# A change to a kernel

A Trainium2 kernel in raw Bass. Each change is traced through the code before it is run; then its result is given, and at the end why.

## The inputs

From the reference program:

~~~python
D_MODEL = 1024
BATCH = 1
SEQ = 2048
DEPTH = 1
N_MIXERS = 2
NORM_EPS = 1e-6
GLA_HEADS = 4
GLA_DK = D_MODEL // 2
GLA_DV = D_MODEL
GLA_DK_HEAD = GLA_DK // GLA_HEADS
GLA_DV_HEAD = GLA_DV // GLA_HEADS
GLA_RANK = 16
GLA_TAU = 16.0
GLA_CHUNK = 64
GLA_IN = 2 * GLA_DK + GLA_DV + GLA_RANK + GLA_DV
DSW_HEADS = 16
DSW_HEAD_DIM = D_MODEL // DSW_HEADS
DSW_WIDTH = DSW_HEADS * DSW_HEAD_DIM
DSW_GROUPS = ((128, 1), (512, 4), (2048, 16))
N_GROUPS = len(DSW_GROUPS)
DSW_IN = N_GROUPS * 3 * DSW_WIDTH + DSW_WIDTH
REL_BUCKETS = 32
REL_MAX_DIST = 2048
CTX_LEN = 256
GRID_W = 64
D_MIX = D_MODEL
D_ATTN = D_MIX // 2
D_CONV = D_MIX - D_ATTN
HEAD_DIM = 64
N_Q_HEADS = D_ATTN // HEAD_DIM
N_KV_HEADS = 2
GROUP = N_Q_HEADS // N_KV_HEADS
ROPE_AXIS_DIM = HEAD_DIM // 2
ROPE_THETA = 10000.0
Q_BLOCK = 128
CONV_WIDTH = 31
CONV_PAD = (CONV_WIDTH - 1) // 2
EPS = 1e-6
Q_LO, Q_HI = 0, D_ATTN
K_LO, K_HI = Q_HI, Q_HI + N_KV_HEADS * HEAD_DIM
D_IN = ZC_HI
def setup_inputs(seed=0):
    out = dict(first_inputs(seed))
    for name, value in second_inputs(seed + 1).items():
        if name != "x":
            out[name + "_2"] = value
    return out
def setup_inputs(seed=0):
    import zlib
    import numpy as np
    out = dict(_drawn_inputs(seed))
    spreads = {}
    factors = {'ctx_2': 8.0,
     'b_mod_2': 4.063,
     'norm_w_2': 3.521,
     'q_norm_w_2': 8.0,
     'k_norm_w_2': 8.0,
     'conv_b_2': 8.0,
     'conv_ln_w_2': 4.416,
     'conv_ln_b_2': 8.0,
     'b_pw_2': 8.0}
    for name, (base, spread) in spreads.items():
        noise = np.random.default_rng([zlib.crc32(name.encode()), seed]).standard_normal(out[name].shape)
        drawn = base * np.exp(spread * noise) if base else spread * noise
        out[name] = __import__('jax').numpy.asarray(drawn.astype(out[name].dtype))
    for name, factor in factors.items():
        out[name] = (out[name] * factor).astype(out[name].dtype)
    return out
~~~

## The kernel

This version passes the check below. Parts that the changes do not touch are left out, as marked.

~~~python
from contextlib import ExitStack
import numpy as np
import concourse.bass as bass
from concourse import mybir
F32 = mybir.dt.float32
F32R = mybir.dt.float32r
U32 = mybir.dt.uint32
ALU = mybir.AluOpType
ACT = mybir.ActivationFunctionType
AX_X = mybir.AxisListType.X
ds = bass.ds
P = 128
SEQ, D = 2048, 1024
KT = D // P
TB = 512
NB = SEQ // TB
NT = TB // P
EPS = 1e-6
UP = 1
GLA_H, GLA_DK, GLA_DV, RANK, CHUNK = 4, 128, 256, 16, 64
# ... lines 21 to 23 left out
COL_Q, COL_K, COL_V, COL_ZA, COL_A, COL_G, COL_ZC = 0, 512, 640, 768, 1280, 1792, 2304
IN2_COLS = ([c for i in range(4) for c in (COL_A + P * i, COL_G + P * i)] + [COL_Q + P * i for i in range(4)] + [COL_K, COL_V]
            + [COL_ZA + P * i for i in range(4)] + [COL_ZC + P * i for i in range(4)])
VROWS = {}
# ... lines 28 to 30 left out
        VROWS[name] = (at, n)
# ... lines 32 to 39 left out
def pools(nc, ctx, phase):
    def sb(name, shape, dt=F32):
        return ctx.enter_context(nc.sbuf_tensor(f"{phase}_{name}", shape, dt))
    def ps(name, shape, dt=F32):
        return ctx.enter_context(nc.psum_tensor(f"{phase}_{name}", shape, dt))
    made = []
    starters = (nc.sync, nc.scalar, nc.vector, nc.gpsimd, nc.tensor)
    def sem(name):
        made.append(nc.alloc_semaphore(f"{phase}_{name}"))
        starters[len(made) % len(starters)].sem_inc(made[-1], UP)
        return made[-1]
    ctx.callback(lambda: clear(nc, made))
    return sb, ps, sem
def modulation(nc, d, keep):
    with ExitStack() as ctx:
        sb, ps, sem = pools(nc, ctx, "mod")
        SLOTS, WC = 4, 512
# ... lines 57 to 63 left out
        bank = [ps(f"bank{i}", [2, WC]) for i in range(2)]
# ... lines 65 to 72 left out
        cols, modv, gains, ident = keep["cols"], keep["modv"], keep["gains"], keep["ident"]
# ... lines 74 to 77 left out
        with nc.Block() as block:
            @block.sync
            def _(sp):
                for n in range(2 * NS):
                    w = d["ada_w"] if n < NS else d["w_mod_2"]
                    if n >= SLOTS:
                        sp.wait_ge(slab_used, UP + n - SLOTS + 1)
                    sp.dma_start(wslab[n % SLOTS][:], w.rearrange("(k p) n -> p k n", p=P)[:, :, WC * (n % NS):WC * (n % NS + 1)]
                                 ).then_inc(slab_landed[n % SLOTS], 16)
            @block.scalar
            def _(act):
                act.dma_start(ident[:], d["ident"]).then_inc(consts_landed, 16)
                act.wait_ge(rows_clear, UP + 1)
                for name, (at, n) in VROWS.items():
                    if name in ("q_norm_w_2", "k_norm_w_2"):
                        for half in range(2):
                            act.dma_start(vrows[at:at + 1, 64 * half:64 * half + 64],
                                          d[name].rearrange("(r c) -> r c", r=1)).then_inc(rows_landed, 16)
                    else:
                        act.dma_start(vrows[at:at + n, :], d[name].rearrange("(r c) -> r c", c=P)).then_inc(rows_landed, 16)
                act.wait_ge(cols_copied, UP + 1)
                act.activation(ctan[:], cols[:, 0:24], ACT.Tanh, scale=0.5).then_inc(tanh_made, 1)
                for n in range(2 * NS):
                    m = n // NS
                    act.wait_ge(slab_used, UP + n + 1)
                    act.activation(rows[m][:, WC * (n % NS):WC * (n % NS + 1)], bank[n % 2][0:1 + m, :], ACT.Copy).then_inc(row_copied, 1)
            @block.tensor
            def _(pe):
                pe.wait_ge(consts_landed, UP + 16)
                pe.wait_ge(rows_landed, UP + 16 * (len(VROWS) + 2))
                pe.transpose(ps_cols[:], vrows[:], ident[:]).then_inc(cols_made, 1)
                pe.wait_ge(silu_made, UP + 1)
                def turn_rows(m, out):
                    pe.wait_ge(row_copied, UP + NS * (m + 1))
                    for j in range(3 * KT):
                        pe.transpose(out[:, j:j + 1] if m == 0 else out[:, j, :], rows[m][:, P * j:P * (j + 1)], ident[0:1 + m, 0:1 + m])
                for n in range(2 * NS):
                    m = n // NS
                    pe.wait_ge(slab_landed[n % SLOTS], UP + 16 * (n // SLOTS) + 16)
                    if n >= 2:
                        pe.wait_ge(row_copied, UP + n - 1)
                    for k in range(KT):
                        lhs = csil[:, k:k + 1] if m == 0 else csil[:].rearrange("p (v k) -> p k v", k=8)[:, k, 1:3]
                        last = pe.matmul(bank[n % 2][0:1 + m, :], lhs, wslab[n % SLOTS][:, k, :], start=(k == 0), stop=(k == KT - 1))
                    last.then_inc(slab_used, 1)
                    if n == NS:
                        turn_rows(0, ps_mod1)
                turn_rows(1, ps_mod2)
                pe.drain().then_inc(mods_made, 1)
            @block.vector
            def _(dve):
                dve.memset(vrows[:], 0.0).then_inc(rows_clear, 1)
                dve.wait_ge(cols_made, UP + 1)
                dve.tensor_copy(cols[:], ps_cols[:]).then_inc(cols_copied, 1)
                dve.wait_ge(tanh_made, UP + 1)
                dve.wait_ge(cols_copied, UP + 1)
                dve.scalar_tensor_tensor(csil[:], ctan[:], 1.0, cols[:, 0:24], ALU.add, ALU.mult).then_inc(mod_step, 1)
                dve.wait_ge(mod_step, UP + 1)
                dve.tensor_scalar(csil[:], csil[:], 0.5, None, ALU.mult).then_inc(silu_made, 1)
                dve.wait_ge(mods_made, UP + 1)
                dve.tensor_tensor(modv[:, 0, :], ps_mod1[:], col("ada_b"), ALU.add).then_inc(mod_step, 1)
                for v in range(2):
                    dve.tensor_tensor(modv[:, 1 + v, :], ps_mod2[:, :, v], col("b_mod_2"), ALU.add).then_inc(mod_step, 1)
                dve.wait_ge(mod_step, UP + 4)
                for v, w in enumerate(("norm_g", "norm_w_2", "norm_w_2")):
                    dve.scalar_tensor_tensor(gains[:, v, :], modv[:, v, 8:16], 1.0, col(w), ALU.add, ALU.mult).then_inc(mod_step, 1)
                dve.tensor_scalar(keep["half_gn"][:], col("gla_norm_g"), 0.5, None, ALU.mult).then_inc(mod_step, 1)
                dve.wait_ge(mod_step, UP + 8)
def newton_rsqrt(dve, y, v, t, step, n):
    dve.tensor_tensor(t, v, y, ALU.mult).then_inc(step, 1)
    dve.wait_ge(step, UP + n + 1)
    dve.scalar_tensor_tensor(t, t, -0.5, y, ALU.mult, ALU.mult).then_inc(step, 1)
    dve.wait_ge(step, UP + n + 2)
    dve.scalar_tensor_tensor(y, t, 1.5, y, ALU.add, ALU.mult).then_inc(step, 2)
# ... lines 152 to 159 left out
def gla_block(nc, d, keep):
# ... lines 161 to 169 left out
    with ExitStack() as ctx:
        sb, ps, sem = pools(nc, ctx, "gla")
        cols, modv, gains, ident = keep["cols"], keep["modv"], keep["gains"], keep["ident"]
# ... lines 173 to 187 left out
        w_hi = [sb(f"w_hi{s}", [P, KT, P], F32R) for s in range(3)]
        w_lo = [sb(f"w_lo{s}", [P, KT, P], F32R) for s in range(3)]
        w2_hi, w2_lo = sb("w2_hi", [P, KT, P], F32R), sb("w2_lo", [P, KT, P], F32R)
# ... lines 191 to 199 left out
        on = sb("on", [P, D])
# ... lines 201 to 217 left out
        x_landed, sq_sum, ms, rs_step, xn = (
            sem(n) for n in ("x_landed", "sq_sum", "ms", "rs_step", "xn"))
        xt, hf, h_hi, h_lo = sem("xt"), sem("hf"), sem("h_hi"), sem("h_lo")
        w_landed = [sem(f"w_landed{s}") for s in range(2)]
        pair_landed = [sem(f"pair_landed{s}") for s in range(3)]
# ... lines 223 to 227 left out
        vt, v_copied = sem("vt"), sem("v_copied")
# ... lines 229 to 234 left out
        xr_landed, xr_t, xr_copied, x1, sq, sq_added, sqs = (
# ... lines 236 to 245 left out
        with nc.Block() as block:
            @block.sync
            def _(sp):
# ... lines 249 to 253 left out
                def load_raw(n):
                    g, col0 = n // 4, P * (n % 4)
# ... lines 256 to 263 left out
                def load_pair(n):
                    j = n % NW
                    sp.wait_ge(proj, UP + n - 2)
                    if n < NW + 3:
                        sp.wait_ge(w_kept[n % 3], UP + 32 * (n // 3))
                    if n < 2 * NW:
                        sp.wait_ge(w_kept[j % 3], UP + 32 * (j // 3 + 1))
                    for part, tile in (("w1_hi", w_hi[n % 3]), ("w1_lo", w_lo[n % 3])):
                        sp.dma_start(tile[:].rearrange("p k n -> p (k n)").bitcast(F32), d[part][j]).then_inc(pair_landed[n % 3], 16)
# ... lines 273 to 281 left out
                    for part, tile in (("w2_hi", w2_hi), ("w2_lo", w2_lo)):
# ... lines 283 to 320 left out
            def _(pool):
# ... lines 322 to 360 left out
            def _(pe):
                def gemm(group, s, banks=G, first_wait=None, between=None):
                    m = group * 4 + s
                    hi, lo = w_hi[m % 3], w_lo[m % 3]
# ... lines 365 to 507 left out
            def _(act):
# ... lines 509 to 521 left out
                def squares_of_x(b, landed):
                    act.wait_ge(x_landed, UP + landed)
                    for t in range(NT):
                        if t:
                            act.wait_ge(sq_sum, UP + b * 4 + t)
                        act.activation(O[:].rearrange("p a b -> p (a b)"), xtok[:, t, :], ACT.Square,
                                       accum_out=xst[:, 0, t:t + 1]).then_inc(sq_sum, 1)
                def shift_x(b, chunks):
                    act.wait_ge(qs_dve, UP + b * 8)
                    act.wait_ge(qs_pool, UP + b * 8)
                    for c in chunks:
                        act.wait_ge(xt, UP + b * 8 + c + 1)
                        act.activation(turned_x(c), XB[c % 2][:], ACT.Identity, bias=modv[:, 0, c:c + 1],
                                       scale=gains[:, 0, c:c + 1]).then_inc(hf, 1)
# ... lines 536 to 563 left out
                for b in range(0, NB):
                    act.wait_ge(glr_done, UP + b + 1)
                    act.activation(glr_t[:], T[0][0:RANK, :], ACT.Copy).then_inc(glr_copied, 1)
                    for j in range(8):
# ... lines 568 to 570 left out
                        act.activation(qk[:, j // 4, j % 4, :], G[j % 2][:], ACT.Copy,
                                       scale=float(GLA_DK) ** -0.5 if j < 4 else 1.0).then_inc(proj_out, 1)
# ... lines 573 to 657 left out
            def _(dve):
# ... lines 659 to 703 left out
                for b in range(0, NB):
# ... lines 705 to 761 left out
                    def rest_of_y(c):
                        dve.wait_ge(y_hi, UP + b * 8 + c + 1)
                        dve.tensor_tensor(a_lo[:, c, :], xr[:, c, :], a_hi[:, c, :].bitcast(F32), ALU.subtract).then_inc(y_lo, 1)
# ... lines 765 to 769 left out
                    def add_squares(c):
                        dve.wait_ge(sq, UP + b * 8 + c + 1)
# ... lines 772 to 775 left out
                        dve.tensor_tensor(eb[:, 3, :], tmp[:, 0, :] if c == 1 else eb[:, 3, :], tmp[:, c % 2, :], ALU.add).then_inc(sq_added, 1)
                    def add_x(c):
                        dve.wait_ge(proj, UP + b * NW + NPROJ + c + 1)
                        dve.wait_ge(xr_copied, UP + b * 8 + c + 1)
                        dve.scalar_tensor_tensor(o_t[:, c, :], G[c % 2][:], modv[:, 0, 16 + c:17 + c], tmp[:, 2 + c % 2, :],
                                                 ALU.mult, ALU.add).then_inc(x1, 1)
# ... lines 782 to 793 left out
                dve.wait_ge(h1, UP + 8 * NB)
HD, NQH, NKV = 64, 8, 2
KEYS, CTX = SEQ + 256, 256
# ... lines 797 to 909 stand in the diff
    NCH = 4
    NTAP = NCH * TAPS
    TAPS_OF_TURN = [8] * 4 + [8] + [7] * 6 + [4, 5, 5, 2, 4, 4, 3, 3, 4, 4, 4]
    CARRIED = sum(TAPS_OF_TURN[:4])
    assert sum(TAPS_OF_TURN) == NTAP and sum(TAPS_OF_TURN[4:8]) <= NTAP // 2
    with ExitStack() as ctx:
        sb, ps, sem = pools(nc, ctx, "proj")
        cols, modv, gains, ident = keep["cols"], keep["modv"], keep["gains"], keep["ident"]
        u_hi = [sb(f"u_hi{i}", [P, KT, TB], F32R) for i in range(2)]
        u_lo = [sb(f"u_lo{i}", [P, KT, TB], F32R) for i in range(2)]
        hbuf = sb("hbuf", [P, KT, TB])
        w_hi = [sb(f"w_hi{s}", [P, KT, P], F32R) for s in range(RING)]
        w_lo = [sb(f"w_lo{s}", [P, KT, P], F32R) for s in range(RING)]
        UB = 2 * LAG
        conv_in = sb("conv_in", [P, NCH, UB + SEQ + PAD])
        CW = TB + LAG
        conv_acc = sb("conv_acc", [P, NCH, CW])
# ... lines 927 to 930 left out
        qraw = sb("qraw", [P, 6, TB])
        conv_rows = qraw[0:TAPS, 4, :]
# ... lines 933 to 936 left out
        G = [ps(f"bank_g{i}", [P, TB]) for i in range(2)]
        BN, BS, BR, BV, BQ = (ps(n, [P, TB]) for n in ("bank_n", "bank_s", "bank_r", "bank_v", "bank_q"))
        consts, cleared, conv_w_turned, conv_w_done = (sem(n) for n in ("consts", "cleared", "conv_w_turned", "conv_w_done"))
        pair_landed = [sem(f"pair_landed{s}") for s in range(RING)]
# ... lines 941 to 947 left out
        vt, v_out, v_stored, z_done = (sem(n) for n in ("vt", "v_out", "v_stored", "z_done"))
        z_stored = [sem(f"z_stored{i}") for i in range(2)]
        zout = sb("zout", [P, 2, TB])
        vraw = qraw[:, 5, :]
        vout = vraw.rearrange("p (t i) -> p t i", t=NT)
        hms, hrs, ht = sb("hms", [P, TB]), sb("hrs", [P, TB]), sb("ht", [P, TB])
        hsquare = (ht, hms)
# ... lines 955 to 960 stand in the diff
        def add_h(eng, b, k):
            eng.wait_ge(hsq, UP + b * KT + k + 1)
            if k > 1:
                eng.wait_ge(hadded, UP + b * (KT - 1) + k - 1)
            eng.tensor_tensor(hrs[:], hsquare[0][:] if k == 1 else hrs[:], hsquare[k % 2][:], ALU.add).then_inc(hadded, 1)
        def window(b):
            return CW if b == NB - 1 else TB
        nc.all_engine_barrier()
# ... lines 969 to 979 stand in the diff
                        sp.dma_start(dst[:], d[src][:, ds(b * TB, TB)]).then_inc(cs_landed, 16)
                    for j in range(NW):
                        if j == 4 and b:
                            sp.wait_ge(taps, UP + b * NTAP)
                            sp.dma_start(conv_y[:, 2:4, ds(b * TB, TB)], conv_acc[:, 2:4, 0:TB]).then_inc(conv_stored[1], 16)
                        if j == 17:
                            sp.wait_ge(taps, UP + b * NTAP + NTAP // 2)
                            sp.dma_start(conv_y[:, 0:2, ds((b + 1) * TB, window(b))], conv_acc[:, 0:2, 0:window(b)]).then_inc(conv_stored[0], 16)
# ... lines 988 to 990 left out
                        if j == 16:
                            sp.wait_ge(v_out, UP + b + 1)
                            sp.dma_start(vtok[:, ds(b * NT + CTX // P, NT), :], vout).then_inc(v_stored, 16)
                        if j >= 14:
# ... lines 995 to 997 left out
                            sp.dma_start(dst, zout[:, i % 2, :]).then_inc(z_stored[i % 2], 16)
                        if j >= 18:
                            for i in ((j - 18,) if j < NW - 1 else (3, 4)):
                                sp.wait_ge(q_done, UP + b * 5 + i + 1)
                                dst = (d["qt"][P * i:P * (i + 1), ds(b * TB, TB)] if i < 4 else
                                       d["kt"][:, ds(b * TB + CTX, TB)])
                                sp.dma_start(dst, qraw[:, i, :]).then_inc(q_stored, 16)
                sp.wait_ge(taps, UP + NB * NTAP)
                sp.dma_start(conv_y[:, 2:4, NB * TB:NB * TB + CW], conv_acc[:, 2:4, :]).then_inc(conv_stored[1], 16)
                for p in range(NCH // 2):
                    sp.wait_ge(conv_stored[p], UP + 16 * NB)
                sp.wait_ge(q_stored, UP + 16 * 5 * NB)
                sp.wait_ge(v_stored, UP + 16 * NB)
# ... lines 1011 to 1016 stand in the diff
                pool.memset(conv_in[:, :, 0:UB], 0.0).then_inc(cleared, 1)
                pool.memset(conv_in[:, :, UB + SEQ:UB + SEQ + PAD], 0.0).then_inc(cleared, 1)
                for b in range(NB):
                    for j in range(NW):
                        if 4 <= j < 4 + KT // 2 and b + 1 < NB:
                            if j == 4:
                                pool.wait_ge(u_done, UP + b * KT + KT)
                            for k in range(max(2 * (j - 4), 1), 2 * (j - 4) + 2):
                                add_h(pool, b + 1, k)
                        if 17 <= j < 22:
                            i = j - 17
                            if i == 0:
                                pool.wait_ge(cs_landed, UP + b * 32 + 32)
                            pool.wait_ge(q_rot, UP + b * 5 + i + 1)
                            pool.tensor_tensor(qraw[:, i, :], qraw[:, i, :], cos[:], ALU.mult).then_inc(q_cos, 1)
                            pool.wait_ge(q_sin, UP + b * 5 + i + 1)
                            pool.wait_ge(q_cos, UP + b * 5 + i + 1)
                            pool.tensor_tensor(qraw[:, i, :], qraw[:, i, :], qsin[:, i % 2, :], ALU.add).then_inc(q_done, 1)
            @block.tensor
            def _(pe):
                pe.wait_ge(consts, UP + 80)
                for c in range(4):
                    last = pe.transpose(BS[:, TAPS * c:TAPS * (c + 1)], conv_rows[:, P * c:P * (c + 1)], ident[0:TAPS, 0:TAPS])
                last.then_inc(conv_w_turned, 1)
                def sum_h(b):
# ... lines 1042 to 1053 stand in the diff
                                pe.wait_ge(u_done, UP + b * 8 + k + 1)
                            for n, (w, a) in enumerate(((hi, u_hi), (hi, u_lo), (lo, u_hi))):
                                last = pe.matmul(G[j % 2][:], w[:, k, :], a[half][:, k, :], start=(k == 0 and n == 0),
                                                 stop=(k == KT - 1 and n == 2))
                        last.then_inc(proj, 1)
                        if 9 <= j < 14:
# ... lines 1060 to 1063 left out
                            pe.matmul(BS[0:NHD, :], head_sum[:, i, :], qsq[:], start=(i == 0), stop=(i == 4)).then_inc(q_sum, 1)
                        if 15 <= j < 20:
# ... lines 1066 to 1068 left out
                            pe.matmul(BQ[:], head_spread[:, i, :], qrs[:], start=True, stop=True).then_inc(q_spread, 1)
                        if 16 <= j < 21:
                            i = j - 16
                            pe.wait_ge(q_n, UP + b * 5 + i + 1)
                            pe.wait_ge(q_sin, UP + b * 5 + i)
                            pe.matmul(BR[:], rot_t[:], qraw[:, i, :], start=True, stop=True).then_inc(q_rot, 1)
# ... lines 1075 to 1085 stand in the diff
                        turn(b, j)
            @block.scalar
            def _(act):
                def square_h(b, k):
                    if k >= 2:
                        act.wait_ge(hadded, UP + b * (KT - 1) + max(k - 2, 1))
                    act.activation(hsquare[k % 2][:], hbuf[:, k, :], ACT.Square).then_inc(hsq, 1)
                def rsqrt_h(b):
                    act.wait_ge(nms, UP + b + 1)
                    act.activation(hrs[:], hms[:], ACT.Ln).then_inc(nln, 1)
                    act.wait_ge(nln, UP + b + 1)
                    act.activation(hrs[:], hrs[:], ACT.Exp, scale=-0.5).then_inc(nrs0, 1)
                def load_pair(n):
# ... lines 1099 to 1109 stand in the diff
                    act.activation(u_hi[b % 2][:, k, :], hbuf[:, k, :], ACT.Identity, bias=modv[:, 1, k:k + 1]).then_inc(u_done_hi, 1)
                act.wait_ge(conv_w_turned, UP + 1)
                act.activation(conv_w[:].rearrange("p c k -> p (c k)"), BS[:, 0:4 * TAPS], ACT.Copy, scale=0.5).then_inc(conv_w_done, 1)
                act.wait_ge(conv_w_done, UP + 1)
                act.activation(spare[:], conv_w[:, 0, 0:1], ACT.Copy).then_inc(evac, 1)
# ... lines 1115 to 1122 stand in the diff
                            act.wait_ge(q_ln, UP + b + 1)
                            act.activation(qrs[:], qrs[:], ACT.Exp, scale=-0.5).then_inc(q_rs0, 1)
                        if 12 <= j < 12 + KT and b + 1 < NB:
# ... lines 1126 to 1133 left out
                        if b * NW + j + RING < NB * NW:
                            load_pair(b * NW + j + RING)
                        if j < 8:
# ... lines 1137 to 1140 left out
                            if j % 2 == 0:
                                act.activation(ga[:, j // 2 % 2, :], G[0][:], ACT.Copy).then_inc(evac, 1)
                            else:
                                act.activation(gt[:, j // 2 % 2, :], G[1][:], ACT.Tanh, scale=0.5).then_inc(evac, 1)
                        elif j < 13:
# ... lines 1146 to 1151 left out
                            act.activation(qsq[:], G[j % 2][:], ACT.Square).then_inc(q_sq, 1)
                            act.activation(qraw[:, i, :], G[j % 2][:], ACT.Copy).then_inc(evac, 1)
                        elif j == 13:
                            act.wait_ge(v_stored, UP + b * 16)
                            act.activation(vraw, G[j % 2][:], ACT.Copy).then_inc(evac, 1)
                        else:
# ... lines 1158 to 1162 left out
                            act.activation(ga[:, i % 2, :], G[j % 2][:], ACT.Copy).then_inc(zraw, 1)
                            act.activation(gt[:, i % 2, :], G[j % 2][:], ACT.Tanh, scale=0.5).then_inc(evac, 1)
                        if j == 9 and b + 1 < NB:
                            rsqrt_h(b + 1)
                        if j == 16:
                            act.wait_ge(vt, UP + b + 1)
                            act.activation(vout, BV[:].rearrange("p (t i) -> p t i", t=NT), ACT.Copy).then_inc(v_out, 1)
            @block.vector
            def _(dve):
                def mean_h(b):
                    dve.wait_ge(nsum, UP + b + 1)
                    dve.tensor_scalar(hms[:], BN[:], 1.0 / D, EPS, ALU.mult, ALU.add).then_inc(nms, 1)
                def rs_h(b):
                    dve.wait_ge(nrs0, UP + b + 1)
                    newton_rsqrt(dve, hrs[:], hms[:], ht[:], nstep, b * 4)
                    dve.wait_ge(nstep, UP + b * 4 + 4)
                def scale_h(b, k):
                    dve.scalar_tensor_tensor(hbuf[:, k, :], hbuf[:, k, :], gains[:, 1, k:k + 1], hrs[:], ALU.mult, ALU.mult).then_inc(hm, 1)
                def rest_u(b, k):
                    dve.wait_ge(u_done_hi, UP + b * 8 + k + 1)
                    dve.scalar_tensor_tensor(u_lo[b % 2][:, k, :], hbuf[:, k, :], modv[:, 1, k:k + 1], u_hi[b % 2][:, k, :].bitcast(F32),
                                             ALU.add, ALU.subtract).then_inc(u_done, 1)
                def tap(b, m):
                    c, k = m // (2 * TAPS) * 2 + m % 2, m % (2 * TAPS) // 2
                    src = conv_in[:, c, ds(b * TB + (UB - LAG - PAD + k), window(b))]
                    acc = conv_acc[:, c, 0:window(b)]
                    if k == 0:
                        dve.tensor_scalar(acc, src, conv_w[:, c, 0:1], None, ALU.mult).then_inc(taps, 1)
                    else:
# ... lines 1192 to 1199 stand in the diff
                    scale_h(0, k)
                    if k:
                        rest_u(0, k - 1)
# ... lines 1203 to 1205 left out
                for b in range(NB):
                    for j in range(NW):
                        if j < 8 and j % 2:
# ... lines 1209 to 1214 stand in the diff
                            dve.wait_ge(q_step, UP + b * 4 + 1)
                            dve.scalar_tensor_tensor(qt[:], qt[:], -0.5, qrs[:], ALU.mult, ALU.mult).then_inc(q_step, 1)
                            dve.wait_ge(q_step, UP + b * 4 + 2)
                            dve.scalar_tensor_tensor(qrs[:], qt[:], 1.5, qrs[:], ALU.add, ALU.mult).then_inc(q_step, 2)
                        if 16 <= j < 21:
                            i = j - 16
                            dve.wait_ge(q_spread, UP + b * 5 + i + 1)
                            at = at_qw if i < 4 else at_kw
                            dve.scalar_tensor_tensor(qraw[:, i, :], qraw[:, i, :], cols[:, at:at + 1], BQ[:], ALU.mult, ALU.mult).then_inc(q_n, 1)
                        if 17 <= j < 22:
# ... lines 1225 to 1232 left out
                            dve.tensor_tensor(qsin[:, i % 2, :], BR[:], sin[:], ALU.mult).then_inc(q_sin, 1)
# ... lines 1234 to 1241 left out
                        if j >= 14:
# ... lines 1243 to 1246 left out
                            dve.scalar_tensor_tensor(zout[:, i % 2, :], gt[:, i % 2, :], 1.0, ga[:, i % 2, :], ALU.add, ALU.mult).then_inc(z_done, 1)
# ... lines 1248 to 1250 left out
                        done = sum(TAPS_OF_TURN[:j])
# ... lines 1252 to 1261 left out
def attention(nc, d, keep):
# ... lines 1263 to 1275 left out
    with ExitStack() as ctx:
        sb, ps, sem = pools(nc, ctx, "att")
        ident = keep["ident"]
# ... lines 1279 to 1297 left out
        (v_landed, ones_landed, k_hi_done, k_lo_done, cleared, ones_row) = (
            sem(n) for n in ("v_landed", "ones_landed", "k_hi_done", "k_lo_done", "cleared", "ones_row"))
# ... lines 1300 to 1327 left out
        with nc.Block() as block:
            @block.sync
            def _(sp):
# ... lines 1331 to 1367 left out
            def _(pool):
                pool.memset(mz[:], 0.0).then_inc(cleared, 1)
                for g in range(NKV):
                    pool.wait_ge(k_hi_done, UP + g + 1)
                    pool.tensor_tensor(k_b[g][0:HD, :], k_raw[g][0:HD, :], k_a[g][0:HD, :].bitcast(F32), ALU.subtract).then_inc(k_lo_done, 1)
                def body(i, s, g, before, after):
                    need(pool, den_sum, i - 1)
                    for j in range(1, POOL_ADDS + 1):
                        pool.wait_ge(p_done, UP + i * NKT + 2 * j + 2)
                        if j > 1:
                            pool.wait_ge(den_pool, UP + i * POOL_ADDS + j - 1)
                        pool.tensor_tensor(den[s][:], pair(0) if j == 1 else den[s][:], pair(j), ALU.add).then_inc(den_pool, 1)
                steps(pool, body)
            @block.tensor
            def _(pe):
# ... lines 1383 to 1456 left out
            def _(act):
# ... lines 1458 to 1502 left out
            def _(dve):
# ... lines 1504 to 1573 left out
def output(nc, d, keep):
    NC = 4
    TILES = NC + KT
    with ExitStack() as ctx:
        sb, ps, sem = pools(nc, ctx, "out")
        cols, modv, ident = keep["cols"], keep["modv"], keep["ident"]
# ... lines 1580 to 1590 left out
        sq = sb("sq", [P, TB])
# ... lines 1592 to 1600 left out
        BM, BV = ps("bank_m", [P, TB]), ps("bank_v", [P, TB])
        w_landed = [sem(f"w_landed{i}") for i in range(4)]
        loads_begun = sem("loads_begun")
        ones_landed, w_hi_done, w_lo_done, lnb_done = (sem(n) for n in ("ones_landed", "w_hi_done", "w_lo_done", "lnb_done"))
# ... lines 1605 to 1611 left out
        stored = [sem(f"stored{i}") for i in range(2)]
# ... lines 1613 to 1618 left out
        with nc.Block() as block:
            @block.sync
            def _(sp):
# ... lines 1622 to 1664 left out
            def _(pool):
                for n in range(2, NWT):
                    pool.wait_ge(w_hi_done, UP + n + 1)
                    pool.tensor_tensor(wo_lo[:, n - 2, :], w_raw[n % 4], wo_hi[:, n - 2, :].bitcast(F32), ALU.subtract).then_inc(w_lo_done, 1)
            @block.tensor
            def _(pe):
# ... lines 1671 to 1714 left out
            def _(act):
# ... lines 1716 to 1746 left out
                def round_w(n):
                    act.wait_ge(w_landed[n % 4], UP + 16 * (n // 4) + 16)
                    if n < 2:
                        act.activation(wp_hi[:, 2 * n:2 * n + 2, :], w_raw[n % 4].rearrange("p (k n) -> p k n", k=2), ACT.Copy,
                                       scale=0.5).then_inc(w_hi_done, 1)
# ... lines 1752 to 1784 left out
            def _(dve):
# ... lines 1786 to 1841 left out
                with dve.Fori(0, NB) as b:
# ... lines 1843 to 1849 left out
                    for j in range(NC):
                        dve.wait_ge(prod, UP + TILES * b + j + 1)
                        dve.scalar_tensor_tensor(z[:, NC + j, :], G[j % 2][:], col("b_pw_2", j), z[:, NC + j, :], ALU.add, ALU.mult).then_inc(gated, 1)
# ... lines 1853 to 1855 left out
                    for c in range(KT):
                        dve.wait_ge(prod, UP + TILES * b + NC + c + 1)
                        dve.scalar_tensor_tensor(h1[:, c, :], G[c % 2][:], half_gate[:, c:c + 1], h1[:, c, :], ALU.mult, ALU.add).then_inc(x_out, 1)
# ... lines 1859 to 1868 left out
                        if c == 6:
                            rest_y(b + 1)
SCRATCH = {"h1t": (D, SEQ), "qt": (512, SEQ), "kt": (P, KEYS), "vtok": (KEYS, P), "za": (512, SEQ), "zc": (512, SEQ),
# ... lines 1872 to 1878 stand in the diff
                "cols": ctx.enter_context(nc.sbuf_tensor("cols", [P, P], F32)),
                "modv": ctx.enter_context(nc.sbuf_tensor("modv", [P, 3, 24], F32)),
                "gains": ctx.enter_context(nc.sbuf_tensor("gains", [P, 3, 8], F32)),
                "half_gn": ctx.enter_context(nc.sbuf_tensor("half_gn", [P, 2], F32))}
        for phase in phases:
            phase(nc, d, keep)
def shape_constants():
# ... lines 1886 to 1896 left out
    place = np.where((i % HD < 32)[:, None], (t // 64)[None, :], (t % 64)[None, :]).astype(np.float32)
    angle = place * freqs[i % 16][:, None].astype(np.float32)
    n = np.arange(5)
    head_of = 2 * n[None, :] + (i // HD)[:, None]
    head_sum = (head_of[:, :, None] == np.arange(10)[None, None, :]).astype(np.float32) / np.float32(HD)
    head_spread = (np.arange(10)[:, None, None] == head_of.T[None, :, :]).astype(np.float32)
    head_ones = (i[:, None] // HD == i[None, :] // HD).astype(np.float32)
    return {"ident": np.eye(P, dtype=np.float32), "sel": sel, "reset": reset, "ones": np.ones((P, P), np.float32),
            "rot_t": rot, "head_ones": head_ones, "head_sum": head_sum, "head_spread": head_spread, "cos": np.cos(angle), "sin": np.sin(angle)}
_INS = ["x", "ctx_2", "c", "c_2", "c_ctx_2", "ada_w", "ada_b", "norm_g", "gla_w_in", "gla_w_alpha", "gla_b_alpha", "gla_norm_g",
        "gla_w_out", "final_g", "w_mod_2", "b_mod_2", "norm_w_2", "w_in_2", "q_norm_w_2", "k_norm_w_2", "conv_w_2", "conv_b_2",
# ... lines 1908 to 1928 left out
~~~

## The check

Each version is built for the chip and then run in the instruction-level simulator with its race detector on. The run must end, and the outputs must be finite and agree with the reference within bounds. A version can fail by a data race, a semaphore race, a deadlock, NaN or inf, wrong values, a read of memory that it has not written, or a refusal by the build. The simulator fills memory that was never written with NaN and refuses most reads of bytes that still belong to an earlier tile.

## Change 1, to the kernel above

~~~diff
--- before.py
+++ after.py
@@ -797,113 +797,6 @@
 TAPS, PAD = 31, 15
 LAG = 16
 CONV_AT = TB + LAG
-def context_keys(nc, d, keep):
-    NC = CTX // P
-    with ExitStack() as ctx:
-        sb, ps, sem = pools(nc, ctx, "ctx")
-        cols, modv, gains, ident = keep["cols"], keep["modv"], keep["gains"], keep["ident"]
-        xc = sb("xc", [P, NC, D])
-        w = sb("w", [P, KT, 2 * P])
-        w_hi, w_lo = sb("w_hi", [P, KT, 2 * P], F32R), sb("w_lo", [P, KT, 2 * P], F32R)
-        u = sb("u", [P, KT, CTX])
-        u_hi, u_lo = sb("u_hi", [P, KT, CTX], F32R), sb("u_lo", [P, KT, CTX], F32R)
-        st = sb("st", [P, 4, NC])
-        junk = sb("junk", [P, NC, D])
-        head_ones = sb("head_ones", [P, P])
-        kraw, ksq, kms, krs, kt = (sb(n, [P, CTX]) for n in ("kraw", "ksq", "kms", "krs", "kt"))
-        vraw, vout = sb("vraw", [P, CTX]), sb("vout", [P, NC, P])
-        XT = [ps(f"bank_xt{i}", [P, 512]) for i in range(2)]
-        BK, BV, BS, BT = (ps(n, [P, 512]) for n in ("bank_k", "bank_v", "bank_s", "bank_t"))
-        landed, w_landed, ones_landed = sem("landed"), sem("w_landed"), sem("ones_landed")
-        sq, ms, ln, rs0, step, xn, xt, um, hi, lo = (sem(n) for n in ("sq", "ms", "ln", "rs0", "step", "xn", "xt", "um", "hi", "lo"))
-        whi, wlo, k_done, v_done, k_read, v_read, ssum, kstep, k_out, vt, v_out, stored = (
-            sem(n) for n in ("whi", "wlo", "k_done", "v_done", "k_read", "v_read", "ssum", "kstep", "k_out", "vt", "v_out", "stored"))
-        at_kw = VROWS["k_norm_w_2"][0]
-        nc.all_engine_barrier()
-        with nc.Block() as block:
-            @block.sync
-            def _(sp):
-                sp.dma_start(xc[:], d["ctx_2"].rearrange("(t p) n -> p t n", p=P)).then_inc(landed, 16)
-                sp.dma_start(w[:], d["w_in_2"].rearrange("(k p) n -> p k n", p=P)[:, :, COL_K:COL_ZA]).then_inc(w_landed, 16)
-                sp.dma_start(head_ones[:], d["head_ones"]).then_inc(ones_landed, 16)
-                sp.wait_ge(k_out, UP + 1)
-                sp.dma_start(d["kt"][:, 0:CTX], kraw[:]).then_inc(stored, 16)
-                sp.wait_ge(v_out, UP + 1)
-                sp.dma_start(d["vtok"].rearrange("(t p) n -> p t n", p=P)[:, 0:NC, :], vout[:]).then_inc(stored, 16)
-                sp.wait_ge(stored, UP + 32)
-            @block.scalar
-            def _(act):
-                act.wait_ge(landed, UP + 16)
-                for t in range(NC):
-                    act.activation(junk[:, t, :], xc[:, t, :], ACT.Square, accum_out=st[:, 0, t:t + 1]).then_inc(sq, 1)
-                act.wait_ge(w_landed, UP + 16)
-                act.activation(w_hi[:], w[:], ACT.Copy).then_inc(whi, 1)
-                act.wait_ge(ms, UP + 1)
-                act.activation(st[:, 2, :], st[:, 1, :], ACT.Ln).then_inc(ln, 1)
-                act.wait_ge(ln, UP + 1)
-                act.activation(st[:, 2, :], st[:, 2, :], ACT.Exp, scale=-0.5).then_inc(rs0, 1)
-                for c in range(KT):
-                    act.wait_ge(xt, UP + c + 1)
-                    act.activation(u[:, c, :], XT[c % 2][:, 0:CTX], ACT.Identity, bias=modv[:, 2, c:c + 1],
-                                   scale=gains[:, 2, c:c + 1]).then_inc(um, 1)
-                act.wait_ge(k_done, UP + 1)
-                act.activation(ksq[:], BK[:, 0:CTX], ACT.Square).then_inc(k_read, 1)
-                act.activation(kraw[:], BK[:, 0:CTX], ACT.Copy).then_inc(k_read, 1)
-                act.wait_ge(v_done, UP + 1)
-                act.activation(vraw[:], BV[:, 0:CTX], ACT.Copy).then_inc(v_read, 1)
-                act.wait_ge(kstep, UP + 1)
-                act.activation(krs[:], kms[:], ACT.Ln).then_inc(ln, 1)
-                act.wait_ge(ln, UP + 2)
-                act.activation(krs[:], krs[:], ACT.Exp, scale=-0.5).then_inc(rs0, 1)
-                act.wait_ge(vt, UP + 1)
-                act.activation(vout[:], BT[:, 0:CTX].rearrange("p (t i) -> p t i", t=NC), ACT.Copy).then_inc(v_out, 1)
-            @block.vector
-            def _(dve):
-                dve.wait_ge(sq, UP + NC)
-                dve.tensor_scalar(st[:, 1, :], st[:, 0, :], 1.0 / D, EPS, ALU.mult, ALU.add).then_inc(ms, 1)
-                dve.wait_ge(whi, UP + 1)
-                dve.tensor_tensor(w_lo[:], w[:], w_hi[:].bitcast(F32), ALU.subtract).then_inc(wlo, 1)
-                dve.wait_ge(rs0, UP + 1)
-                newton_rsqrt(dve, st[:, 2, :], st[:, 1, :], st[:, 3, :], step, 0)
-                dve.wait_ge(step, UP + 4)
-                for t in range(NC):
-                    dve.tensor_scalar(xc[:, t, :], xc[:, t, :], st[:, 2, t:t + 1], None, ALU.mult).then_inc(xn, 1)
-                for c in range(KT):
-                    dve.wait_ge(um, UP + c + 1)
-                    dve.tensor_copy(u_hi[:, c, :], u[:, c, :]).then_inc(hi, 1)
-                    dve.wait_ge(hi, UP + c + 1)
-                    dve.tensor_tensor(u_lo[:, c, :], u[:, c, :], u_hi[:, c, :].bitcast(F32), ALU.subtract).then_inc(lo, 1)
-                dve.wait_ge(ssum, UP + 1)
-                dve.tensor_scalar(kms[:], BS[:, 0:CTX], 1.0 / HD, EPS, ALU.mult, ALU.add).then_inc(kstep, 1)
-                dve.wait_ge(rs0, UP + 2)
-                newton_rsqrt(dve, krs[:], kms[:], kt[:], step, 4)
-                dve.wait_ge(step, UP + 8)
-                dve.wait_ge(k_read, UP + 2)
-                dve.scalar_tensor_tensor(kraw[:], kraw[:], cols[:, at_kw:at_kw + 1], krs[:], ALU.mult, ALU.mult).then_inc(k_out, 1)
-            @block.tensor
-            def _(pe):
-                pe.wait_ge(xn, UP + NC)
-                for c in range(KT):
-                    if c >= 2:
-                        pe.wait_ge(um, UP + c - 1)
-                    for t in range(NC):
-                        last = pe.transpose(XT[c % 2][:, P * t:P * (t + 1)], xc[:, t, P * c:P * (c + 1)], ident[:])
-                    last.then_inc(xt, 1)
-                pe.wait_ge(wlo, UP + 1)
-                for bank, done, col0 in ((BK, k_done, 0), (BV, v_done, P)):
-                    for k in range(KT):
-                        pe.wait_ge(lo, UP + k + 1)
-                        for n, (a, b) in enumerate(((w_hi, u_hi), (w_hi, u_lo), (w_lo, u_hi))):
-                            last = pe.matmul(bank[:, 0:CTX], a[:, k, col0:col0 + P], b[:, k, :], start=(k == 0 and n == 0),
-                                             stop=(k == KT - 1 and n == 2))
-                    last.then_inc(done, 1)
-                pe.wait_ge(ones_landed, UP + 16)
-                pe.wait_ge(k_read, UP + 1)
-                pe.matmul(BS[:, 0:CTX], head_ones[:], ksq[:], start=True, stop=True).then_inc(ssum, 1)
-                pe.wait_ge(v_read, UP + 1)
-                for t in range(NC):
-                    last = pe.transpose(BT[:, P * t:P * (t + 1)], vraw[:, P * t:P * (t + 1)], ident[:])
-                last.then_inc(vt, 1)
 def projections(nc, d, keep):
     NW = 22
     RING = 4
@@ -955,6 +848,24 @@
         spare = sb("spare", [P, 1])
         qsin = sb("qsin", [P, 2, TB])
         zraw = sem("zraw")
+        NC = CTX // P
+        CTX_TILES = (12, 13)
+        x_ctx = conv_acc[:].rearrange("p c n -> p (c n)")[:, 0:NC * D].rearrange("p (t n) -> p t n", t=NC)
+        u_ctx = qsin
+        u_ctx_hi, u_ctx_lo = u_hi[1][:, :, 0:CTX], u_lo[1][:, :, 0:CTX]
+        k_ctx, k_sq = qraw[:, 0, 0:CTX], qraw[:, 0, CTX:2 * CTX]
+        k_ms, k_rs = qraw[:, 1, 0:CTX], qraw[:, 1, CTX:2 * CTX]
+        k_t, v_ctx = qraw[:, 2, 0:CTX], qraw[:, 2, CTX:2 * CTX]
+        v_ctx_out = qraw[:, 3, 0:CTX].rearrange("p (t i) -> p t i", t=NC)
+        head_ones = sb("head_ones", [P, P])
+        x_st = sb("x_st", [P, 4, NC])
+        BK, BX = BR, ps("bank_x", [P, TB])
+        ones_landed = sem("ones_landed")
+        x_landed, x_sq, x_ms, x_ln, x_rs0, x_step, x_n, x_t, x_u, x_hi, x_lo = (
+            sem(n) for n in ("x_landed", "x_sq", "x_ms", "x_ln", "x_rs0", "x_step", "x_n", "x_t", "x_u", "x_hi", "x_lo"))
+        ck_done, cv_done, ck_read, cv_read, ck_sum, ck_ms, ck_ln, ck_rs0, ck_step, ck_out, cv_turned, cv_out, ctx_stored = (
+            sem(n) for n in ("ck_done", "cv_done", "ck_read", "cv_read", "ck_sum", "ck_ms", "ck_ln", "ck_rs0", "ck_step", "ck_out",
+                             "cv_turned", "cv_out", "ctx_stored"))
         h1t = d["h1t"].rearrange("(c p) t -> p c t", p=P)
         conv_y = d["conv_y"].rearrange("(c p) t -> p c t", p=P)
         vtok = d["vtok"].rearrange("(t p) n -> p t n", p=P)
@@ -969,11 +880,17 @@
         with nc.Block() as block:
             @block.sync
             def _(sp):
+                sp.dma_start(x_ctx, d["ctx_2"].rearrange("(t p) n -> p t n", p=P)).then_inc(x_landed, 16)
                 sp.dma_start(hbuf[:], h1t[:, :, 0:TB]).then_inc(h_landed, 16)
+                sp.dma_start(head_ones[:], d["head_ones"]).then_inc(ones_landed, 16)
                 for dst, src in ((rot_t, "rot_t"), (head_sum, "head_sum"), (head_spread, "head_spread"), (ones, "ones"), (conv_rows, "conv_w_2")):
                     sp.dma_start(dst[:], d[src]).then_inc(consts, 16)
                 sp.wait_ge(u_done, UP + 8)
                 sp.dma_start(hbuf[:], h1t[:, :, TB:2 * TB]).then_inc(h_landed, 16)
+                sp.wait_ge(cv_out, UP + 1)
+                sp.dma_start(vtok[:, 0:NC, :], v_ctx_out).then_inc(ctx_stored, 16)
+                sp.wait_ge(ck_out, UP + 1)
+                sp.dma_start(d["kt"][:, 0:CTX], k_ctx).then_inc(ctx_stored, 16)
                 for b in range(NB):
                     sp.wait_ge(q_done, UP + b * 5)
                     for dst, src in ((cos, "cos"), (sin, "sin")):
@@ -1011,6 +928,7 @@
                 for i in range(2):
                     sp.wait_ge(z_stored[i], UP + 16 * 4 * NB)
                 sp.wait_ge(h_landed, UP + 16 * NB)
+                sp.wait_ge(ctx_stored, UP + 32)
             @block.gpsimd
             def _(pool):
                 pool.memset(eps[:], EPS).then_inc(cleared, 1)
@@ -1042,12 +960,40 @@
                     pe.wait_ge(nms, UP + b)
                     pe.wait_ge(hadded, UP + (b + 1) * (KT - 1))
                     pe.matmul(BN[:], ones[:], hrs[:], start=True, stop=True).then_inc(nsum, 1)
+                def turn_ctx():
+                    pe.wait_ge(x_n, UP + NC)
+                    for c in range(KT):
+                        if c >= 2:
+                            pe.wait_ge(x_u, UP + c - 1)
+                        bank = (BV, BQ)[c % 2]
+                        for t in range(NC):
+                            last = pe.transpose(bank[:, P * t:P * (t + 1)], x_ctx[:, t, P * c:P * (c + 1)], ident[:])
+                        last.then_inc(x_t, 1)
+                def project_ctx():
+                    for slot, bank, done in ((2, BK, ck_done), (3, BX, cv_done)):
+                        pe.wait_ge(pair_landed[slot], UP + 32)
+                        for k in range(KT):
+                            pe.wait_ge(x_lo, UP + k + 1)
+                            for n, (w, u) in enumerate(((w_hi[slot], u_ctx_hi), (w_hi[slot], u_ctx_lo), (w_lo[slot], u_ctx_hi))):
+                                last = pe.matmul(bank[:, 0:CTX], w[:, k, :], u[:, k, :], start=(k == 0 and n == 0),
+                                                 stop=(k == KT - 1 and n == 2))
+                        last.then_inc(done, 1)
+                def finish_ctx():
+                    pe.wait_ge(ones_landed, UP + 16)
+                    pe.wait_ge(ck_read, UP + 1)
+                    pe.matmul(BQ[:, 0:CTX], head_ones[:], k_sq, start=True, stop=True).then_inc(ck_sum, 1)
+                    pe.wait_ge(cv_read, UP + 1)
+                    for t in range(NC):
+                        last = pe.transpose(BV[:, P * t:P * (t + 1)], v_ctx[:, P * t:P * (t + 1)], ident[:])
+                    last.then_inc(cv_turned, 1)
+                turn_ctx()
                 sum_h(0)
+                project_ctx()
                 def turn(b, j):
                         m = b * NW + j
                         hi, lo = w_hi[m % RING], w_lo[m % RING]
                         half = b % 2
-                        pe.wait_ge(pair_landed[m % RING], UP + 32 * (m // RING + 1))
+                        pe.wait_ge(pair_landed[m % RING], UP + 32 * (m // RING + 1 + (m % RING >= 2)))
                         pe.wait_ge(evac, UP + b * NW + j)
                         for k in range(KT):
                             if j == 0:
@@ -1075,11 +1021,14 @@
                         if j == 15:
                             pe.wait_ge(evac, UP + b * NW + 15)
                             pe.wait_ge(v_out, UP + b)
+                            pe.wait_ge(cv_out, UP + 1)
                             for t in range(NT):
                                 last = pe.transpose(BV[:, P * t:P * (t + 1)], vraw[:, P * t:P * (t + 1)], ident[:])
                             last.then_inc(vt, 1)
                         if j == 8 and b + 1 < NB:
                             sum_h(b + 1)
+                        if j == 1 and b == 0:
+                            finish_ctx()
                 pe.wait_ge(conv_w_done, UP + 1)
                 for b in range(NB):
                     for j in range(NW):
@@ -1099,11 +1048,32 @@
                     j = n % NW
                     for part, tile in (("w2_hi", w_hi[n % RING]), ("w2_lo", w_lo[n % RING])):
                         act.dma_start(tile[:].rearrange("p k n -> p (k n)").bitcast(F32), d[part][j]).then_inc(pair_landed[n % RING], 16)
-                for n in range(RING):
+                def load_ctx_pair(slot):
+                    for part, tile in (("w2_hi", w_hi[slot]), ("w2_lo", w_lo[slot])):
+                        act.dma_start(tile[:].rearrange("p k n -> p (k n)").bitcast(F32), d[part][CTX_TILES[slot - 2]]).then_inc(pair_landed[slot], 16)
+                def shift_ctx(c):
+                    act.wait_ge(x_t, UP + c + 1)
+                    if c >= 2:
+                        act.wait_ge(x_lo, UP + c - 1)
+                    act.activation(u_ctx[:, c % 2, 0:CTX], (BV, BQ)[c % 2][:, 0:CTX], ACT.Identity, bias=modv[:, 2, c:c + 1],
+                                   scale=gains[:, 2, c:c + 1]).then_inc(x_u, 1)
+                for slot in range(2, 4):
+                    load_ctx_pair(slot)
+                for n in range(2):
                     load_pair(n)
+                act.wait_ge(x_landed, UP + 16)
+                for i in range(NC):
+                    if i:
+                        act.wait_ge(x_sq, UP + i)
+                    act.activation(zout[:].rearrange("p a b -> p (a b)"), x_ctx[:, i, :], ACT.Square, accum_out=x_st[:, 0, i:i + 1]).then_inc(x_sq, 1)
+                act.wait_ge(x_ms, UP + 1)
+                act.activation(x_st[:, 2, :], x_st[:, 1, :], ACT.Ln).then_inc(x_ln, 1)
+                act.wait_ge(x_ln, UP + 1)
+                act.activation(x_st[:, 2, :], x_st[:, 2, :], ACT.Exp, scale=-0.5).then_inc(x_rs0, 1)
                 act.wait_ge(h_landed, UP + 16)
                 for k in range(KT):
                     square_h(0, k)
+                    shift_ctx(k)
                 rsqrt_h(0)
                 def round_u(b, k):
                     act.wait_ge(hm, UP + b * 8 + k + 1)
@@ -1115,8 +1085,24 @@
                 act.wait_ge(cleared, UP + 3)
                 for k in range(KT):
                     round_u(0, k)
+                act.wait_ge(ck_done, UP + 1)
+                act.activation(k_sq, BK[:, 0:CTX], ACT.Square).then_inc(ck_read, 1)
+                act.activation(k_ctx, BK[:, 0:CTX], ACT.Copy).then_inc(ck_read, 1)
+                act.wait_ge(cv_done, UP + 1)
+                act.activation(v_ctx, BX[:, 0:CTX], ACT.Copy).then_inc(cv_read, 1)
+                for n in range(2, RING):
+                    load_pair(n)
                 for b in range(NB):
                     for j in range(NW):
+                        if b == 0 and j == 3:
+                            act.wait_ge(cv_turned, UP + 1)
+                            act.activation(v_ctx_out, BV[:, 0:CTX].rearrange("p (t i) -> p t i", t=NC), ACT.Copy).then_inc(cv_out, 1)
+                            act.wait_ge(ck_ms, UP + 1)
+                            act.activation(k_rs, k_ms, ACT.Ln).then_inc(ck_ln, 1)
+                            act.wait_ge(ck_ln, UP + 1)
+                            act.activation(k_rs, k_rs, ACT.Exp, scale=-0.5).then_inc(ck_rs0, 1)
+                        if b == 0 and j == 8:
+                            act.wait_ge(ctx_stored, UP + 32)
                         if j == 14:
                             act.wait_ge(q_sum, UP + b * 5 + 5)
                             act.activation(qrs[:], BS[0:NHD, :], ACT.Ln, bias=eps[:]).then_inc(q_ln, 1)
@@ -1192,8 +1178,22 @@
                         dve.wait_ge(taps, UP + b * NTAP + m - 1)
                         dve.scalar_tensor_tensor(acc, src, conv_w[:, c, k:k + 1], acc, ALU.mult, ALU.add).then_inc(taps, 1)
                 at_qw, at_kw = VROWS["q_norm_w_2"][0], VROWS["k_norm_w_2"][0]
-                for k in range(1, KT):
-                    add_h(dve, 0, k)
+                def split_ctx(c):
+                    dve.wait_ge(x_u, UP + c + 1)
+                    dve.tensor_copy(u_ctx_hi[:, c, :], u_ctx[:, c % 2, 0:CTX]).then_inc(x_hi, 1)
+                    dve.wait_ge(x_hi, UP + c + 1)
+                    dve.tensor_tensor(u_ctx_lo[:, c, :], u_ctx[:, c % 2, 0:CTX], u_ctx_hi[:, c, :].bitcast(F32), ALU.subtract).then_inc(x_lo, 1)
+                dve.wait_ge(x_sq, UP + NC)
+                dve.tensor_scalar(x_st[:, 1, :], x_st[:, 0, :], 1.0 / D, EPS, ALU.mult, ALU.add).then_inc(x_ms, 1)
+                dve.wait_ge(x_rs0, UP + 1)
+                newton_rsqrt(dve, x_st[:, 2, :], x_st[:, 1, :], x_st[:, 3, :], x_step, 0)
+                dve.wait_ge(x_step, UP + 4)
+                for i in range(NC):
+                    dve.tensor_scalar(x_ctx[:, i, :], x_ctx[:, i, :], x_st[:, 2, i:i + 1], None, ALU.mult).then_inc(x_n, 1)
+                for k in range(KT):
+                    if k:
+                        add_h(dve, 0, k)
+                    split_ctx(k)
                 mean_h(0)
                 rs_h(0)
                 for k in range(KT):
@@ -1209,6 +1209,15 @@
                             dve.wait_ge(evac, UP + b * NW + j + 2)
                             dst = conv_in[:, j // 2, ds(b * TB + UB, TB)]
                             dve.scalar_tensor_tensor(dst, gt[:, j // 2 % 2, :], 1.0, ga[:, j // 2 % 2, :], ALU.add, ALU.mult).then_inc(glu, 1)
+                        if b == 0 and j == 2:
+                            dve.wait_ge(ck_sum, UP + 1)
+                            dve.tensor_scalar(k_ms, BQ[:, 0:CTX], 1.0 / HD, EPS, ALU.mult, ALU.add).then_inc(ck_ms, 1)
+                        if b == 0 and j == 4:
+                            dve.wait_ge(ck_rs0, UP + 1)
+                            newton_rsqrt(dve, k_rs, k_ms, k_t, ck_step, 0)
+                            dve.wait_ge(ck_step, UP + 4)
+                            dve.wait_ge(ck_read, UP + 2)
+                            dve.scalar_tensor_tensor(k_ctx, k_ctx, cols[:, at_kw:at_kw + 1], k_rs, ALU.mult, ALU.mult).then_inc(ck_out, 1)
                         if j == 14:
                             dve.wait_ge(q_rs0, UP + b + 1)
                             dve.scalar_tensor_tensor(qt[:], BS[0:NHD, :], EPS, qrs[:], ALU.add, ALU.mult).then_inc(q_step, 1)
@@ -1872,7 +1881,7 @@
            "conv_y": (512, CONV_AT + SEQ), "att": (512, SEQ),
            "w1_hi": (32, P, KT * P), "w1_lo": (32, P, KT * P),
            "w2_hi": (22, P, KT * P), "w2_lo": (22, P, KT * P)}
-PHASES = [modulation, gla_block, context_keys, projections, attention, output]
+PHASES = [modulation, gla_block, projections, attention, output]
 def program(nc, d, phases=PHASES):
     with ExitStack() as ctx:
         keep = {"ident": ctx.enter_context(nc.sbuf_tensor("ident_sb", [P, P], F32)),
~~~

### Trace

1. Hunks in order.
 - `context_keys` goes, with its buffers, banks, semaphores and stores to `kt[:, 0:CTX]` and `vtok` tiles 0..1.
 - `projections` gains views: `x_ctx` in `conv_acc`, `u_ctx = qsin`, `u_ctx_hi/lo` in `u_hi[1]`/`u_lo[1]`, and K/V scratch in `qraw` rows 0..3. It gains `head_ones`, `x_st`, bank `BX`, alias `BK = BR` and 25 semaphores.
 - sync: two early loads, two stores, a final wait on `ctx_stored`.
 - PE: `turn_ctx`, `project_ctx`, `finish_ctx`, a shifted `pair_landed` count, a `cv_out` wait at j = 15.
 - ACT: pair loads for slots 2 and 3, statistics, `shift_ctx`, K/V evacuation, work at b = 0 j = 3, a wait at j = 8.
 - DVE: statistics, `split_ctx`, work at j = 2 and j = 4.
 - `PHASES` drops one entry.

2. Space. PSUM: `G` has 2 banks and `BN, BS, BR, BV, BQ` are 5, so `BX` makes 8 of 8, each `[P, 512]` fp32 = 2 KiB. SBUF growth is `head_ones` 512 B and `x_st` 32 B per partition. Several sizes in this phase are left out, so no total can be formed. The semaphore growth is 25, and the deleted phase used 3 + 10 + 12 = 25 of its own. All are created ahead of `nc.all_engine_barrier()`, so their opening increments are ordered before use.

3. Shapes. `conv_acc` has 4 * 528 = 2112 floats and `x_ctx` takes 2 * 1024 = 2048. `zout` flattened is 1024 wide, matching `x_ctx[:, i, :]`. `qraw` rows are 512 wide, and each holds two halves of 256. `conv_rows` is row 4 and `vraw` row 5, outside rows 0..3. `CTX_TILES = (12, 13)`: `IN2_COLS` has 8 A/G entries, then 4 Q, so index 12 is `COL_K` and 13 is `COL_V`. That is correct.

4. Statistics. ACT waits `x_landed` 16, squares tile 0, waits `x_sq` 1 before overwriting `zout`, then squares tile 1. DVE waits `x_sq` 2 and writes row 1 of `x_st`. ACT does Ln, waits `x_ln`, does Exp. DVE waits `x_rs0` and runs Newton; the increments 1, 1, 2 make 4, and `x_step` 4 is awaited before row 2 is used as a pointer scalar. The Trainium skill's page on VectorE says the DRAIN does not make a same-engine read after write safe; these waits cover each one. The in-place scaling of `x_ctx` follows ACT's reads through `x_sq`.

5. Does the interleaved loop lock up? Trip 0: ACT squares 0, waits `x_t` 1 (PE needs only `x_n` 2), gives `x_u` 1; DVE gives `x_lo` 1. Trip 1: square 1, `x_t` 2, `x_u` 2; DVE `add_h(0, 1)` needs `hsq` 2, then `x_lo` 2. Trip 2: `square_h` needs `hadded` 1, PE c = 2 needs `x_u` 1, `shift_ctx(2)` needs `x_lo` 1. Trip 4: `hadded` 2, PE `x_u` 3, `x_lo` 3. Trip 7: `hadded` 5, PE `x_u` 6, `x_lo` 6; then DVE adds 7 and splits 7. Every wait names an earlier trip or an earlier action in the same trip. `sum_h(0)` then finds `hadded` 7, and `mean_h(0)` follows `split_ctx(7)`. No cycle.

6. Reuse within that loop. `u_ctx` slot c % 2 is rewritten after `x_lo` c - 1, which means split c - 2 has completed; its copy was awaited through `x_hi`. Bank `(BV, BQ)[c % 2]` is rewritten after `x_u` c - 1, so ACT's read c - 2 is over. PE and ACT are on different banks otherwise.

7. Weight slots. ACT raises `pair_landed[2]` and `[3]` by 32 each with tiles 12 and 13. PE waits for 32. Could `load_pair(2)` overwrite a slot in use, or feed that wait? It is issued after ACT has waited for `ck_done` and `cv_done`, on the last matmuls reading slots 2 and 3. So the first wait sees only 32 increments. In the main loop m = 2 waits 32 * (0 + 1 + 1) = 64; m = 0 waits 32; m = 6 waits 96; m = 87 (slot 3) waits 32 * (21 + 2) = 736, and slot 3 receives 1 + 22 pairs = 736. Counts agree.

8. Are the `w2_hi`/`w2_lo` tiles for 12 and 13 in DRAM when ACT loads them at once? The old phase stood between `gla_block` and these reads. The lines that store the tiles and close that block are left out; the printed lines cannot settle it. Tiles 12 and 13 were already in the set read here.

9. `project_ctx` waits `x_lo` k + 1, so `u_ctx_hi/lo` are complete; all matmul operands are float32r. The later owners of `u_hi[1]` and `u_lo[1]` are `round_u(1, k)` and `rest_u(1, k)`. ACT has already passed `ck_done` and `cv_done`, and DVE follows `u_done_hi`. Closed.

10. `finish_ctx` writes `BQ` and `BV`. ACT's last reads of those are shifts 7 and 6; PE has passed `x_lo` 8, which DVE raised after `x_u` 8. `k_sq` is ready at `ck_read` 1, `v_ctx` at `cv_read` 1, and `head_ones` at `ones_landed` 16.

11. Main-loop deadlock. `evac` carries one extra from `spare`, so PE turn 1 waits only for that increment, then runs `finish_ctx`. DVE j = 1 waits `evac` 3, ACT turns 0 and 1. DVE j = 2 waits `ck_sum` and gives `ck_ms`. ACT j = 3 waits `cv_turned` and `ck_ms`, both ahead, gives `ck_rs0`, then evacuates turn 3. DVE j = 3 needs `evac` 5 and gets it. DVE j = 4 finds `ck_rs0` and gives `ck_out`. Sync is blocked on `cv_out`, then `ck_out`, but issued the second `hbuf` load earlier; its cos/sin loads are needed only from j = 17. ACT j = 8 waits `ctx_stored` 32, fed by both stores. Taps at these turns are partly left out. No cycle.

12. `qraw` handover. ACT writes rows 0..4 from j = 8, after both stores landed: 32 is the full count of two DMAs, so partial completion cannot pass it. `k_ms`, `k_rs`, `k_t` are last read before `ck_out`; `v_ctx` before `cv_turned`. DVE waits `ck_step` 4 and `ck_read` 2 before the in-place `k_ctx` product. `at_kw` is defined above that use.

13. Bank handover. `BR` is rewritten at j = 16, after ACT's two reads of `BK`, which precede its main-loop evacuations. `BQ` is rewritten from j = 15: PE has passed evacuations later than ACT's `ck_ms` wait. `BV` at j = 15 waits `cv_out`. `BS` has no new use.

14. `conv_acc`: the first tap on DVE follows `x_u` 8, which follows the last PE transpose of `x_ctx`. `qsin` and `zout` are next written by DVE late in block 0, after the ACT uses it waited for. The removed stores reappear with the same layouts, and sync ends with `ctx_stored` 32, so attention's reads are covered. Arithmetic matches the deleted phase term for term.

15. Weighing. No fault was found. The riskiest new access is the reload of weight slots 2 and 3 over the context tiles, closed by `act.wait_ge(cv_done, UP + 1)` before `load_pair(n)`. Residual doubt lies in the unprinted SBUF sizes and the end of `gla_block`. A pass is forecast.

Verdict before the run: it passes the check (chance of passing: 88 in 100).

### Result

The version passed the check. It also gave the right result on a Trainium2 chip.

## Why change 1 passed

A near version failed with a semaphore race:

~~~text
SemaphoreRace: Activation (I-12363) waits for semaphore $145 proj_x_landed >= 17, which can be met by SP (I-9387) (incremented it to 17) and also by SP (I-9389) (incremented it to 33): on hardware the wait may pass after either.
~~~

From that version to this one:

~~~diff
--- before.py
+++ after.py
@@ -861,4 +861,5 @@
         x_st = sb("x_st", [P, 4, NC])
         BK, BX = BR, ps("bank_x", [P, TB])
+        ones_landed = sem("ones_landed")
         x_landed, x_sq, x_ms, x_ln, x_rs0, x_step, x_n, x_t, x_u, x_hi, x_lo = (
             sem(n) for n in ("x_landed", "x_sq", "x_ms", "x_ln", "x_rs0", "x_step", "x_n", "x_t", "x_u", "x_hi", "x_lo"))
@@ -882,5 +883,5 @@
                 sp.dma_start(x_ctx, d["ctx_2"].rearrange("(t p) n -> p t n", p=P)).then_inc(x_landed, 16)
                 sp.dma_start(hbuf[:], h1t[:, :, 0:TB]).then_inc(h_landed, 16)
-                sp.dma_start(head_ones[:], d["head_ones"]).then_inc(x_landed, 16)
+                sp.dma_start(head_ones[:], d["head_ones"]).then_inc(ones_landed, 16)
                 for dst, src in ((rot_t, "rot_t"), (head_sum, "head_sum"), (head_spread, "head_spread"), (ones, "ones"), (conv_rows, "conv_w_2")):
                     sp.dma_start(dst[:], d[src]).then_inc(consts, 16)
@@ -979,5 +980,5 @@
                         last.then_inc(done, 1)
                 def finish_ctx():
-                    pe.wait_ge(x_landed, UP + 32)
+                    pe.wait_ge(ones_landed, UP + 16)
                     pe.wait_ge(ck_read, UP + 1)
                     pe.matmul(BQ[:, 0:CTX], head_ones[:], k_sq, start=True, stop=True).then_inc(ck_sum, 1)
~~~

The place most easily broken is the first ACT wait on the context rows, `act.wait_ge(x_landed, UP + 16)`. With `UP = 1` it waits for 17.

Here `x_landed` has one producer, the `x_ctx` load. `head_ones`, which SP issues two DMAs later with no wait between, raises `ones_landed`, and `finish_ctx` waits on that.

In the near version both loads raised `x_landed`. The message names SP I-9387 (to 17) and I-9389 (to 33) as two increments that can meet ACT's wait for 17. The new `ones_landed` line, the changed `then_inc` and the changed PE wait are the whole difference. PE's old wait for the total, `UP + 32`, was sound; the partial wait on ACT was not.

The deciding rule comes from the message: on hardware the wait may pass after either DMA. The Trainium skill's DMA page agrees: completion is not FIFO, and early engine increments of one DMA can fill another's count. ACT could then square rows not yet landed (not run).

Shared semaphores that remain are safe in other ways: `ctx_stored` is awaited only at its full 32, and the second `h_landed` load is issued after `u_done` 8. The reload of weight slots 2 and 3 follows `ck_done` and `cv_done`.

The trace in hindsight. The forecast was right. Steps 5 to 7 and 9 to 13 carried it: the interleaved loop has no cycle, slot 3 gets 23 pairs, 23 * 32 = 736, and the scratch views and banks are handed over behind waits. The near version's fault was hardly asked about: step 4 took "ACT waits `x_landed` 16" without looking for a second producer, and step 10 only listed `ones_landed` 16. Step 7 put that question to `pair_landed` and step 12 to `ctx_stored`, but no step put it to `x_landed`. Steps 2, 8 and 11 left doubts on unprinted lines: SBUF sizes, the end of `gla_block`, and the taps. The build and the simulator pass settle space, races and deadlock for this version; the separately reported chip run gave the right result.

To carry over. When loads are moved into a merged phase, list for each DMA semaphore every ungated DMA that raises it: a wait for less than the full total needs its own semaphore or a gate before the next DMA.
